# A change to a kernel

A Trainium2 kernel in Tile for eight cores. Each change is traced through the code before it is run; then its result is given, and at the end why.

## The inputs

From the reference program:

~~~python
D_MODEL = 2048
BATCH = 1
SEQ = 256
DEPTH = 1
CHUNK = 64
Q_BLOCK = 128
MIX_WIDTH = D_MODEL
EPS = 1e-6
MLA_HEADS = 8
MLA_Q_LORA = 512
MLA_KV_LORA = 256
MLA_NOPE = 128
MLA_ROPE = 64
MLA_V = 128
ROPE_BASE = 10000.0
SB_HEADS = 8
SB_DIM = 64
FOX_HEADS = 8
FOX_DIM = 64
IN_SIZES = (MLA_Q_LORA, MLA_KV_LORA, MLA_ROPE, 3 * SB_HEADS * SB_DIM, 3 * FOX_HEADS * FOX_DIM, FOX_HEADS)
IN_WIDTH = MLA_Q_LORA + MLA_KV_LORA + MLA_ROPE + 3 * SB_HEADS * SB_DIM + 3 * FOX_HEADS * FOX_DIM + FOX_HEADS
OUT_SIZES = (MLA_HEADS * MLA_V, SB_HEADS * SB_DIM, FOX_HEADS * FOX_DIM)
D_FF = 4 * D_MODEL
kernel_name = 'hybrid_mla_stickbreak_fox_block'
_drawn_inputs = setup_float32
def setup_float32(seed: int = 0) -> dict:
    key = jax.random.key(0)
    ks = jax.random.split(key, 20)
    n = jax.random.normal
    f32 = jnp.float32
    L, D = DEPTH, D_MODEL
    return {
        'x': n(ks[0], (BATCH, SEQ, D), f32),
        'c': n(ks[1], (BATCH, D), f32),
        'w_ada': n(ks[2], (L, D, 6 * D), f32) * (0.5 * D ** -0.5),
        'b_ada': n(ks[3], (L, 6 * D), f32) * 0.01,
        'norm_mix': 1.0 + 0.02 * n(ks[4], (L, D), f32),
        'w_in': n(ks[5], (L, D, IN_WIDTH), f32) * D ** -0.5,
        'q_norm': 1.0 + 0.02 * n(ks[6], (L, MLA_Q_LORA), f32),
        'w_uq': n(ks[7], (L, MLA_Q_LORA, MLA_HEADS * (MLA_NOPE + MLA_ROPE)), f32) * MLA_Q_LORA ** -0.5,
        'kv_norm': 1.0 + 0.02 * n(ks[8], (L, MLA_KV_LORA), f32),
        'w_ukv': n(ks[9], (L, MLA_KV_LORA, MLA_HEADS * (MLA_NOPE + MLA_V)), f32) * MLA_KV_LORA ** -0.5,
        'b_forget': 0.1 * n(ks[10], (L, FOX_HEADS), f32),
        'out_norm': 1.0 + 0.02 * n(ks[11], (L, MIX_WIDTH), f32),
        'w_out': n(ks[12], (L, MIX_WIDTH, D), f32) * MIX_WIDTH ** -0.5,
        'norm_ffn': 1.0 + 0.02 * n(ks[13], (L, D), f32),
        'w_ff1': n(ks[14], (L, D, D_FF), f32) * D ** -0.5,
        'w_ff2': n(ks[15], (L, D_FF, D), f32) * D_FF ** -0.5,
        'final_norm': 1.0 + 0.02 * n(ks[16], (D,), f32),
    }
def setup_float32(seed=0):
    import zlib
    import numpy as np
    out = dict(_drawn_inputs(seed))
    spreads = {}
    factors = {'b_ada': 2.997,
     'norm_mix': 8.0,
     'q_norm': 8.0,
     'kv_norm': 8.0,
     'b_forget': 8.0,
     'out_norm': 21.845,
     'norm_ffn': 16.76,
     'final_norm': 24.563}
    for name, (base, spread) in spreads.items():
        noise = np.random.default_rng([zlib.crc32(name.encode()), seed]).standard_normal(out[name].shape)
        drawn = base * np.exp(spread * noise) if base else spread * noise
        out[name] = __import__('jax').numpy.asarray(drawn.astype(out[name].dtype))
    for name, factor in factors.items():
        out[name] = (out[name] * factor).astype(out[name].dtype)
    return out
def setup_inputs():
    return {k: jnp.asarray(v).astype(jnp.bfloat16) for k, v in setup_float32(0).items()}
~~~

## The kernel

This version passes the check below.

~~~python
from contextlib import ExitStack
import numpy as np
import concourse.bass as bass
import concourse.tile as tile
from concourse import mybir
CORES = ("core_a", "core_b", "hbm")
BF = mybir.dt.bfloat16
F16 = mybir.dt.float16
F32 = mybir.dt.float32
ACT = mybir.ActivationFunctionType
OP = mybir.AluOpType
AX = mybir.AxisListType
ET = mybir.EngineType
EPS = 1e-6
NEG = -1e30
def input_shard_spec():
    return {
        "w_uq": (None, None, CORES),
        "w_ukv": (None, None, CORES),
        "w_out": (None, None, CORES),
        "norm_mix": (None, CORES),
        "norm_ffn": (None, CORES),
        "w_ff1": (None, None, CORES),
        "w_ff2": (None, CORES, None),
        "final_norm": (CORES,),
        "b_forget": (None, CORES),
    }
def rope_table():
    pos = np.arange(256, dtype=np.float32)
    inv = np.float32(10000.0) ** (-np.arange(0, 64, 2, dtype=np.float32) / np.float32(64))
    ang = pos[:, None] * inv[None, :].astype(np.float32)
    c, s = np.cos(ang).T, np.sin(ang).T
    return np.concatenate([c, c, s, s], axis=0).astype(np.float16)
def gate_rows():
    m = np.zeros((8, 128), np.float16)
    m[np.arange(8), 120 + np.arange(8)] = 1.0
    return m
def kernel(tc: tile.TileContext, ins: dict, outs: list) -> None:
    nc = tc.nc
    out = outs[0]
    V, S, G, T = nc.vector, nc.scalar, nc.gpsimd, nc.tensor
    table = nc.inline_tensor(rope_table())
    gates = nc.inline_tensor(gate_rows())
    def mm(o, lhsT, rhs, start, stop):
        return T.matmul(o, lhsT, rhs, start=start, stop=stop, skip_group_check=True)
    with ExitStack() as late:
        late.enter_context(tc.manual_schedule(engines={ET.SP, ET.PE, ET.Activation, ET.DVE, ET.Pool}))
        sp = late.enter_context(tc.sbuf_pool(name="sb", bufs=1))
        pp = late.enter_context(tc.psum_pool(name="ps", bufs=4))
        def sb(shape, dt, name):
            return sp.tile(shape, dt, name=name, tag=name)
        early = tc.sbuf_pool(name="early", bufs=1)
        ep = early.__enter__()
        def eb(shape, dt, name, tag=None, bufs=1):
            return ep.tile(shape, dt, name=name, tag=tag or name, bufs=bufs)
        def acc(name, shape=(128, 512), dt=F32):
            return pp.tile(list(shape), dt, name=name, tag="acc")
        def tmp(name, shape=(128, 512), dt=F32):
            return pp.tile(list(shape), dt, name=name, tag="tmp")
        S.preload_act_table_set("natural_log_exp_and_others")
        cb = sb([128, 16], BF, "cb")
        S.dma_start(out=cb[:], in_=ins["c"][0].rearrange("(p k) -> p k", k=16))
        wukv = sb([128, 2, 256], BF, "wukv")
        S.dma_start(out=wukv[:], in_=ins["w_ukv"][0].rearrange("(k p) n -> p k n", p=128))
        vr = sb([14, 128], BF, "vr")
        pid = nc.sync.partition_id()
        pid_v = nc.vector.partition_id()
        pid_g = nc.gpsimd.partition_id()
        chain = []
        def after(d, i):
            tc.add_manual_dep(d.ins, i.ins.name,
                              mybir.DependencyInfo(mybir.DependencyClass.Sync, mybir.DependencyReason.DATA),
                              reason="keeps the DMA queues free for an exchange")
        def ld(o, i, depth=4, hold=None):
            d = nc.sync.dma_start(out=o, in_=i)
            if len(chain) >= depth:
                after(d, chain[-depth])
            if hold is not None:
                after(d, hold)
            chain.append(d)
            return d
        xo = sb([128, 2, 256], BF, "xo")
        nc.sync.dma_start(out=xo[:], in_=ins["x"][0].rearrange("(t p) n -> p t n", p=128)[:, :, bass.ds(pid * 256, 256)])
        wada = ins["w_ada"][0].rearrange("(p k) n -> p k n", k=16)
        def ada_tile(blk):
            return eb([128, 16, 256], BF, f"wa{blk}", tag="wa", bufs=4)
        def ada_load(blk, k0=0, k1=16, step=4, **kw):
            for k in range(k0, k1, step):
                ld(wa[blk][:, k:k + step, :], wada[:, k:k + step, bass.ds(pid * 256 + blk * 2048, 256)], **kw)
        wa = {b: ada_tile(b) for b in (1, 0)}
        pid_s = nc.scalar.partition_id()
        bada = ins["b_ada"][0].rearrange("(b n) -> b n", b=6)
        for j in range(2):
            S.dma_start(out=vr[2 + 6 * j:8 + 6 * j, :], in_=bada[:, bass.ds(pid_s * 256 + j * 128, 128)])
        S.dma_start(out=vr[0:2, :], in_=ins["norm_mix"][0].rearrange("(k p) -> k p", p=128))
        for k0, k1 in ((0, 8), (8, 13), (13, 16)):
            for b in (1, 0):
                ada_load(b, k0, k1, k1 - k0, depth=99)
        win = ins["w_in"][0].rearrange("(r j p) n -> p j r n", p=128, j=2)
        wm = eb([128, 2, 8, 128], BF, "wm")
        for j in range(2):
            ld(wm[:, j, :, :], win[:, j, :, bass.ds(pid * 128 + ((pid + 1) >> 3) * 2888, 128)], depth=99)
        w3 = eb([128, 2, 8, 384], BF, "w3")
        wuq = sb([128, 4, 256], BF, "wuq")
        gsel = sb([128, 1], F16, "gsel")
        vr2 = sb([4, 128], BF, "vr2")
        gr = sb([8, 128], BF, "gr")
        V.memset(gr[:], 1.0)
        bfg = sb([128, 1], BF, "bfg")
        cs = sb([128, 256], F16, "cs")
        wo = sb([128, 16, 256], BF, "wo")
        w1 = sb([128, 8, 2, 1024], BF, "w1")
        w1src = ins["w_ff1"][0].rearrange("(r j p) n -> p r j n", p=128, j=2)
        w2a = sb([128, 8, 1024], BF, "w2a")
        w2src = ins["w_ff2"][0].rearrange("(k p) n -> p k n", p=128)
        def w2_load(dst, n):
            for k in (0, 2, 4, 6):
                ld(dst[:, k:k + 2, (n % 2) * 512:(n % 2) * 512 + 512], w2src[:, k:k + 2, n * 512:(n + 1) * 512])
        def w3_load(j, hold):
            for r0 in (0, 4):
                ld(w3[:, j, r0:r0 + 4, :], win[:, j, r0:r0 + 4, bass.ds(pid * 384 + 832, 384)], hold=hold)
                hold = None
        def loads_attention(hold):
            ld(wuq[:, :, 0:192], ins["w_uq"][0].rearrange("(k p) n -> p k n", p=128), hold=hold)
            nc.sync.dma_start(out=cs[:], in_=table[:, :])
            wa[2] = ada_tile(2)
            ada_load(2, 0, 12)
        def wo_load(b, hold=None):
            if b:
                ld(wo[b * 64 - 64:b * 64, 8:16, :],
                   ins["w_out"][0, 512 + b * 512:1024 + b * 512, :].rearrange("(r p) n -> p r n", p=64), hold=hold)
                return
            for r0 in (0, 4):
                ld(wo[:, r0:r0 + 4, :], ins["w_out"][0, r0 * 128:r0 * 128 + 512, :].rearrange("(r p) n -> p r n", p=128))
        def loads_rest(hold):
            ada_load(2, 12, 16, hold=hold)
            wo_load(0)
            wa[4] = ada_tile(4)
            ada_load(4)
            wo_load(1)
            wo_load(2)
            wa[3] = ada_tile(3)
            ada_load(3)
        def w1_load(j, rs, hold=None):
            for r in rs:
                ld(w1[:, r, j, :], w1src[:, r, j, :], hold=hold)
                hold = None
        def loads_ffn(hold):
            w1_load(0, range(5, 8), hold)
            w1_load(1, range(8))
            w2_load(w2a, 0)
            w2_load(w2a, 1)
        def select(t, pat, base, mul, op, f):
            G.affine_select(out=t, in_=t, pattern=pat, compare_op=op, fill=f, base=base, channel_multiplier=mul)
        def const(shape, dt, name, fill, sel=()):
            t = sb(shape, dt, name)
            G.memset(t[:], fill)
            for a in sel:
                select(t[:], *a)
            return t
        a2s = sb([128, 8, 256], F16, "a2s")
        V.memset(a2s[:], 0.0)
        eps = sb([128, 1], F32, "eps")
        V.memset(eps[:], EPS)
        one1 = sb([128, 1], F32, "one1")
        V.memset(one1[:], 1.0)
        ones = sb([128, 128], BF, "ones")
        V.memset(ones[:], 1.0)
        ident = const([128, 128], BF, "ident", 1.0, [([[-1, 128]], 0, 1, OP.is_equal, 0.0)])
        ident16 = sb([128, 128], F16, "ident16")
        V.tensor_copy(ident16[:], ident[:])
        ssx_all = sb([128, 8, 2], F32, "ssx_all")
        h_all = [sb([128, 8, 256], F16, f"h_all{j}") for j in range(2)]
        pg = sb([128, 8, 256], F16, "pg")
        ssp_all = sb([8, 256], F32, "ssp_all")
        a2r = sb([128, 8, 256], F16, "a2r")
        ob_all = sb([128, 8, 256], BF, "ob_all")
        oa_all = sb([128, 8, 256], BF, "oa_all")
        ss_all = sb([8, 256], F32, "ss_all")
        rs_all = [sb([128, 8, 256], BF, f"rs_all{h}") for h in range(2)]
        ss3_all = [sb([128, 8, 1], F32, f"ss3_all{h}") for h in range(2)]
        yfin = [sb([128, 8, 258], BF, f"yfin{h}") for h in range(2)]
        y_all = [t[:, :, 0:257] for t in yfin]
        fin = [t[:, :, 0:256] for t in yfin]
        shared = [ssx_all, *h_all, pg, ssp_all, a2r, ob_all, oa_all, ss_all, *rs_all, *ss3_all, *yfin]
        with tc.collective(replica_groups=[list(range(8))], sems=17, shared_outs=[t[:] for t in shared]) as cc:
            sems = list(cc.sems)
            def send(dst, src, repeat=None, rearrange=None):
                sem = sems.pop(0)
                inc = cc.remote_dma_broadcast_einops(dst, src, remote_sem=sem, repeat=repeat, rearrange=rearrange)
                cc.wait_inc(sem, inc, acquire=[dst])
            GATHER = "R p f -> S p R f"
            SCATTER = "R p S f -> S p R f"
            ssx = sb([128, 2], F32, "ssx")
            for t in range(2):
                xj = sb([128, 256], BF, f"xj{t}")
                V.scalar_tensor_tensor(out=xj[:], in0=xo[:, t, :], scalar=1.0, in1=xo[:, t, :], op0=OP.mult, op1=OP.mult,
                                       accum_out=ssx[:, t:t + 1])
            send(ssx_all[:], ssx[:], repeat=GATHER)
            identf = const([128, 128], F32, "identf", 1.0, [([[-1, 128]], 0, 1, OP.is_equal, 0.0)])
            nones = const([128, 128], BF, "nones", -1.0)
            mcaus = const([128, 128], BF, "mcaus", 0.0, [([[-1, 128]], 0, 1, OP.is_ge, NEG)])
            mchunk = const([128, 128], BF, "mchunk", 0.0)
            G.memset(mchunk[0:64, 64:128], NEG)
            mstrict = const([128, 128], BF, "mstrict", 0.0, [([[1, 128]], 0, -1, OP.is_gt, NEG)])
            nrev = const([128, 128], BF, "nrev", -1.0, [([[-1, 128]], 0, 1, OP.is_ge, 0.0)])
            ptri = sb([128, 256], F16, "ptri")
            G.memset(ptri[:], 1.0)
            select(ptri[:, 0:128], [[1, 128]], 0, -1, OP.is_ge, 0.0)
            ce = sb([128, 16], F32, "ce")
            S.activation(ce[:], cb[:], ACT.Exp, scale=-1.0)
            V.tensor_scalar_add(ce[:], ce[:], 1.0)
            V.reciprocal(ce[:], ce[:])
            ca = sb([128, 16], F16, "ca")
            V.tensor_mul(ca[:], ce[:], cb[:])
            mps = acc("mps")
            def mod_steps(k0, k1):
                for k in range(k0, k1):
                    for j in range(4):
                        mm(mps[:, j:j + 1], wa[1 - j // 2][:, k, (j % 2) * 128:(j % 2) * 128 + 128], ca[:, k:k + 1],
                           k == 0 and j == 0, k == 15)
            mod_steps(0, 8)
            rx = sb([128, 2], F32, "rx")
            V.reduce_sum(rx[:], ssx_all[:].rearrange("p r t -> p t r"), axis=AX.X)
            S.activation(rx[:], rx[:], ACT.Ln, scale=1.0 / 2048, bias=eps[:])
            S.activation(rx[:], rx[:], ACT.Exp, scale=-0.5)
            S.dma_start(out=gr[0:4, :], in_=ins["q_norm"][0].rearrange("(k p) -> k p", p=128))
            S.dma_start(out=gr[4:6, :], in_=ins["kv_norm"][0].rearrange("(k p) -> k p", p=128))
            S.dma_start(out=vr2[2:4, :], in_=ins["norm_ffn"][0].rearrange("(k p) -> k p", p=128))
            S.dma_start(out=bfg[:], in_=ins["b_forget"][:, :].to_broadcast([128, 1]))
            S.dma_start(out=gsel[:], in_=gates[bass.ds(pid_s, 1), :].rearrange("o p -> p o"))
            onorm = ins["out_norm"]
            S.dma_start(out=vr2[0:1, :], in_=onorm[:, bass.ds(pid_s * 128, 128)])
            S.dma_start(out=vr2[1:2, :].rearrange("o (a n) -> o a n", a=2),
                        in_=onorm[:, 1024:2048].rearrange("o (a n) -> o a n", a=2)[:, :, bass.ds(pid_s * 64, 64)])
            xs = sb([128, 2, 256], F16, "xs")
            for t in range(2):
                V.tensor_scalar(xs[:, t, :], xo[:, t, :], rx[:, t:t + 1], None, op0=OP.mult)
            xsp = tmp("xsp", (128, 1024), F16)
            for j in range(2):
                for t in range(2):
                    T.transpose(xsp[:, j * 256 + t * 128:j * 256 + (t + 1) * 128], xs[:, t, j * 128:(j + 1) * 128], ident16[:])
            xsT = sb([128, 2, 256], F16, "xsT")
            V.tensor_copy(xsT[:], xsp[:, 0:512].rearrange("p (j n) -> p j n", j=2))
            vtp = tmp("vtp", (128, 1024), BF)
            T.transpose(vtp[:, 0:14], vr[:], ident[0:14, 0:14])
            vc = sb([128, 14], F32, "vc")
            V.tensor_copy(vc[:], vtp[:, 0:14])
            def bcol(b):
                return vc[:, 2 + b:14:6]
            madd = sb([128, 4], F32, "madd")
            V.tensor_scalar(madd[:, 0:2], bcol(1), 1.0, None, op0=OP.add)
            V.tensor_copy(madd[:, 2:4], bcol(0))
            mmul = sb([128, 4], F32, "mmul")
            V.memset(mmul[:, 2:4], 1.0 / 64)
            V.tensor_scalar(mmul[:, 0:2], vc[:, 0:2], 1.0 / 64, None, op0=OP.mult)
            mod_steps(8, 16)
            modc = sb([128, 4], F32, "modc")
            V.tensor_add(modc[:], mps[:, 0:4], madd[:])
            V.tensor_mul(modc[:], modc[:], mmul[:])
            for j in range(2):
                ho = sb([128, 256], F16, f"ho{j}")
                last = V.tensor_scalar(ho[:], xsT[:, j, :], modc[:, j:j + 1], modc[:, 2 + j:3 + j], op0=OP.mult, op1=OP.add)
                send(h_all[j][:], ho[:], repeat=GATHER)
            rot = const([64, 128], BF, "rot", 0.0, [([[-1, 128]], 0, 1, OP.not_equal, 1.0),
                                                   ([[-1, 128]], 96, 1, OP.not_equal, 1.0)])
            select(rot[:, 64:128], [[-1, 64]], -32, 1, OP.not_equal, -1.0)
            twice = const([128, 128], BF, "twice", 0.0)
            for base in (0, 64, -64):
                select(twice[:], [[-1, 128]], base, 1, OP.not_equal, 1.0)
            fold = const([128, 64], BF, "fold", 0.0)
            for base in (0, 64):
                select(fold[:], [[-1, 64]], -base, 1, OP.not_equal, 1.0)
            blk = const([128, 128], BF, "blk", 0.0)
            G.memset(blk[0:64, 0:64], 1.0)
            G.memset(blk[64:128, 64:128], 1.0)
            ones8 = const([8, 128], F32, "ones8", 1.0)
            fones = const([128, 128], BF, "fones", 1.0)
            G.memset(fones[:, 0:64], 0.0)
            epsb = const([128, 1], F32, "epsb", EPS)
            G.memset(epsb[64:128, :], 0.0)
            tsel = sb([8, 130], F32, "tsel")
            G.memset(tsel[:], 0.0)
            G.memset(tsel[0:4, 0:1], 0.5)
            G.memset(tsel[0:6, 1:130], 1.0)
            G.memset(tsel[0:4, 1:130], 0.0)
            vb = const([128, 4, 128], BF, "vb", 0.0)
            w3_load(0, last)
            w3_load(1, None)
            warm = tmp("warm")
            for i in range(15):
                mm(warm[:, 0:256], ident16[:], a2s[:, 0, :], i == 0, i == 14)
            vtg = tmp("vtg", (128, 1024), BF)
            T.transpose(vtg[:, 0:8], gr[:], ident[0:8, 0:8])
            gc = sb([128, 8], F32, "gc")
            V.tensor_copy(gc[:], vtg[:, 0:8])
            gown = sb([128, 1], F32, "gown")
            V.tensor_copy(gown[:], gc[:, bass.ds(pid_v, 1)])
            xop = tmp("xop", (128, 1024), BF)
            for j in range(2):
                for t in range(2):
                    T.transpose(xop[:, j * 256 + t * 128:j * 256 + (t + 1) * 128], xo[:, t, j * 128:(j + 1) * 128], ident[:])
            xoT = sb([128, 2, 256], F32, "xoT")
            V.tensor_copy(xoT[:], xop[:, 0:512].rearrange("p (j n) -> p j n", j=2))
            nbf = sb([128, 1], F32, "nbf")
            V.tensor_scalar(nbf[:], bfg[:], -1.0, None, op0=OP.mult)
            KS = [(j, r) for j in range(2) for r in range(8)]
            pm = acc("pm")
            for k, (j, r) in enumerate(KS):
                mm(pm[:, 0:256], wm[:, j, r, :], h_all[j][:, r, :], k == 0, k == 15)
            pmb = sb([128, 256], F16, "pmb")
            last = V.tensor_scalar(pmb[:], pm[:, 0:256], gown[:], None, op0=OP.mult)
            send(pg[:], pmb[:], repeat=GATHER)
            loads_attention(last)
            sqp = sb([128, 256], BF, "sqp")
            S.square(sqp[:], pm[:, 0:256])
            p3 = [acc(f"p3{i}") for i in range(3)]
            p3.append(tmp("p3b"))
            def p3_step(k, i):
                j, r = KS[k]
                if i < 2:
                    mm(p3[i][:, 0:256], w3[:, j, r, i * 128:(i + 1) * 128], h_all[j][:, r, :], k == 0, k == 15)
                    return
                for t in range(2):
                    mm(p3[2 + t][:, 0:128], w3[:, j, r, 256:384], h_all[j][:, r, t * 128:(t + 1) * 128], k == 0, k == 15)
            vc2 = sb([128, 4], F32, "vc2")
            for k in range(12):
                if k == 2:
                    vtp2 = tmp("vtp2", (128, 1024), BF)
                    T.transpose(vtp2[:, 0:4], vr2[:], ident[0:4, 0:4])
                    V.tensor_copy(vc2[:], vtp2[:, 0:4])
                    sst = tmp("sst")
                    mm(sst[0:1, 0:256], ones[:, 0:1], sqp[:], True, True)
                    sso = sb([1, 256], F32, "sso")
                    S.copy(sso[:], sst[0:1, 0:256])
                    send(ssp_all[:], sso[:], repeat="R p f -> S (R p) f")
                for i in range(3):
                    p3_step(k, i)
            for i in range(3):
                for k in range(12, 16):
                    p3_step(k, i)
            G.tensor_scalar(wuq[:, :, 192:224], wuq[:, :, 160:192], -1.0, None, op0=OP.mult)
            G.tensor_copy(wuq[:, :, 224:256], wuq[:, :, 128:160])
            def put(eng, pid_e, i, half):
                rows = slice(64 * half, 64 * half + 64)
                dst = a2s[rows, bass.ds((pid_e * 6 + 2 * i + half) & 7, 1), :]
                return (V.tensor_copy if eng is V else S.copy)(dst, p3[i][rows, 0:256].unsqueeze(1))
            v0, v1 = put(V, pid_v, 0, 0), put(V, pid_v, 0, 1)
            s0, s1 = put(S, pid_s, 1, 0), put(S, pid_s, 1, 1)
            def put2(eng, pid_e, t, half):
                rows = slice(64 * half, 64 * half + 64)
                dst = a2s[rows, bass.ds((pid_e * 6 + 4 + half) & 7, 1), t * 128:(t + 1) * 128]
                return (V.tensor_copy if eng is V else S.copy)(dst, p3[2 + t][rows, 0:128].unsqueeze(1))
            v2, v3_ = put2(V, pid_v, 0, 0), put2(V, pid_v, 0, 1)
            s2, s3_ = put2(S, pid_s, 1, 0), put2(S, pid_s, 1, 1)
            by = ((v0, 0, 0), (v1, 1, 0), (s0, 0, 1), (s1, 1, 1), (v2, 0, 2), (v3_, 1, 2), (s2, 0, 3), (s3_, 1, 3))
            for n, (a, h, x) in enumerate(by):
                for b, g, y in by[:n]:
                    if h == g and (a.ins.engine != b.ins.engine):
                        tc.declare_no_dep(a.ins, b.ins, reason="six different slots")
            last = s2
            send(a2r[:], a2s[:], rearrange=SCATTER)
            loads_rest(last)
            TILES = ((0, 128), (128, 256))
            st = tmp("st")
            gt = acc("gt")
            rp = tmp("rp")
            kps = acc("kps")
            qps = acc("qps")
            vps = acc("vps")
            z = tmp("z")
            fs = tmp("fs")
            for t in range(2):
                mm(gt[:, t:t + 1], pg[:, 7, t * 128:(t + 1) * 128], gsel[:], t == 0, True)
            mm(gt[:, 256:512], rot[:], pg[0:64, 6, :], False, True)
            mm(st[:, 256:512], tsel[:, 2:130], ssp_all[:], True, True)
            for k in range(4):
                mm(rp[:, 0:256], wuq[:, k, 128:256], pg[:, k, :], k == 0, k == 3)
            fx = sb([128, 2], F32, "fx")
            V.tensor_scalar(fx[:], gt[:, 0:2], -64.0, nbf[:], op0=OP.mult, op1=OP.add)
            fa = sb([128, 2], F32, "fa")
            S.activation(fa[:], fx[:], ACT.Abs)
            S.activation(fa[:], fa[:], ACT.Exp, scale=-1.0)
            S.activation(fa[:], fa[:], ACT.Ln, bias=one1[:])
            rq = sb([128, 256], F16, "rq")
            rk = sb([128, 256], F16, "rk")
            V.tensor_mul(rk[:], gt[:, 256:512], cs[:])
            mm(kps[:, 256:512], twice[:], rk[:], True, True)
            for t in range(2):
                mm(st[:, 2 * t:2 * t + 2], ssp_all[:, t * 128:(t + 1) * 128], tsel[:, 0:2], False, True)
            for k in range(2):
                mm(kps[:, 0:256], wukv[:, k, 0:128], pg[:, 4 + k, :], False, k == 1)
            for t in range(2):
                for k in range(2):
                    mm(vps[:, t * 128:(t + 1) * 128], pg[:, 4 + k, t * 128:(t + 1) * 128], wukv[:, k, 128:256], k == 0 and t == 0, k == 1)
            for t in range(2):
                mm(z[:, 256 * t:256 * t + 128], ident[:], mstrict[:], t == 0, False)
            for k in range(4):
                mm(qps[:, 0:256], wuq[:, k, 0:128], pg[:, k, :], k == 0, k == 3)
            V.tensor_mul(rq[:], rp[:, 0:256], cs[:])
            rkb = sb([128, 256], F32, "rkb")
            S.activation(rkb[:], st[:, 256:512], ACT.Ln, scale=4096.0 / 256, bias=eps[:])
            S.activation(rkb[:], rkb[:], ACT.Exp, scale=-0.5)
            rc = sb([128, 4], F32, "rc")
            S.activation(rc[:], st[:, 0:4], ACT.Ln, scale=4096.0 / 256, bias=eps[:])
            S.activation(rc[:], rc[:], ACT.Exp, scale=-0.5)
            lf = sb([128, 2], F32, "lf")
            V.scalar_tensor_tensor(out=lf[:], in0=fx[:], scalar=0.0, in1=fa[:], op0=OP.max, op1=OP.add)
            lfh = sb([128, 2, 2], F16, "lfh")
            V.tensor_copy(lfh[:, 0, :], lf[:])
            rkk = sb([128, 256], F16, "rkk")
            V.tensor_copy(rkk[:], kps[:, 256:512])
            V.tensor_sub(lfh[:, 1, :], lf[:], lfh[:, 0, :])
            knT = sb([128, 256], F16, "knT")
            V.tensor_mul(knT[:], kps[:, 0:256], rkb[:])
            qnT = sb([128, 256], F16, "qnT")
            S.copy(qnT[:], qps[:, 0:256])
            def got(t, p):
                e = ((p + 2) >> 3, (p >> 2) + 1, (((p + 6) >> 3) & 1) + 2)[t % 3]
                return a2r[:, bass.ds(e + 4 * (t // 3), 1), :].squeeze(1)
            q3 = [sb([128, 256], F16, f"q3{i}") for i in range(2)]
            k3 = [sb([128, 256], F16, f"k3{i}") for i in range(2)]
            v3 = [sb([128, 256], F16, f"v3{i}") for i in range(2)]
            V.tensor_scalar(k3[0][:], got(1, pid_v), 32.0, None, op0=OP.mult)
            V.tensor_scalar(q3[0][:], got(0, pid_v), 16.0, None, op0=OP.mult)
            V.tensor_scalar(k3[1][:], got(4, pid_v), 32.0, None, op0=OP.mult)
            V.tensor_scalar(q3[1][:], got(3, pid_v), 16.0, None, op0=OP.mult)
            for i in range(2):
                G.tensor_copy(v3[i][:], got(3 * i + 2, pid_g))
            qsc = sb([128, 2], F32, "qsc")
            V.tensor_scalar(qsc[:], rc[:, 0:4:2], float(4096 * 192.0 ** -0.5), None, op0=OP.mult)
            vsc = sb([128, 4], F32, "vsc")
            V.tensor_scalar(vsc[:], rc[:], 64.0, None, op0=OP.mult)
            vm = sb([128, 2, 128], BF, "vm")
            for t in range(2):
                V.tensor_scalar(vm[:, t, :], vps[:, t * 128:(t + 1) * 128], vsc[:, 2 * t + 1:2 * t + 2], None, op0=OP.mult)
            mm(z[:, 0:256], k3[0][:, 0:128], q3[0][:], False, False)
            mm(z[:, 256:384], k3[0][:, 128:256], q3[0][:, 128:256], False, False)
            ms_ = tmp("msc")
            for t, (lo, n) in enumerate(TILES):
                qs = slice(t * 128, (t + 1) * 128)
                mm(ms_[:, lo + n - 128:lo + n], ident[:], mchunk[:], t == 0, False)
                mm(ms_[:, lo:lo + n], rq[:, qs], rkk[:, 0:n], False, False)
                mm(ms_[:, lo:lo + n], qnT[:, qs], knT[:, 0:n], False, True)
            for t, (lo, n) in enumerate(TILES):
                mm(fs[:, lo + n - 128:lo + n], ident[:], mcaus[:], t == 0, False)
            for i in range(2):
                f0, f1 = (lfh[:, i, t:t + 1].to_broadcast([128, 128]) for t in range(2))
                mm(fs[:, 0:128], f0, ptri[:, 0:128], False, False)
                mm(fs[:, 128:384], f0, ptri[:], False, False)
                mm(fs[:, 256:384], f1, ptri[:, 0:128], False, False)
            for t, (lo, n) in enumerate(TILES):
                mm(fs[:, lo:lo + n], q3[1][:, t * 128:(t + 1) * 128], k3[1][:, 0:n], False, True)
            vtok = acc("vtok", (128, 8, 64))
            for i in range(2):
                for t in range(2):
                    mm(vtok[:, 2 * i + t, :], v3[i][:, t * 128:(t + 1) * 128], fold[:], i + t == 0, True)
            def sm_max(sc, scale, name):
                mx = sb([128, 2], F32, name + "mx")
                for t, (lo, n) in enumerate(TILES):
                    V.reduce_max(mx[:, t:t + 1], sc[:, lo:lo + n], axis=AX.X)
                if scale is None:
                    V.tensor_scalar(mx[:], mx[:], -1.0, None, op0=OP.mult)
                else:
                    V.scalar_tensor_tensor(out=mx[:], in0=mx[:], scalar=-1.0, in1=scale[:], op0=OP.mult, op1=OP.mult)
                return mx
            def sm_exp(sc, mx, scale, name):
                pb = sb([128, 384], BF, name + "pb")
                for t, (lo, n) in enumerate(TILES):
                    S.activation(pb[:, lo:lo + n], sc[:, lo:lo + n], ACT.Exp, bias=mx[:, t:t + 1],
                                 scale=1.0 if scale is None else scale[:, t:t + 1])
                return pb
            def sm_t(pb, name):
                pt = tmp(name + "pt", (128, 1024), BF)
                for i in range(3):
                    T.transpose(pt[:, i * 128:(i + 1) * 128], pb[:, i * 128:(i + 1) * 128], ident[:])
                pT = sb([128, 384], BF, name + "pT")
                V.tensor_copy(pT[:], pt[:, 0:384])
                return pT
            last_op = [None]
            def weigh(o, v, w, first, final):
                mm(o[:, 0:256], v(0), w[:, 0:256], first, False)
                mm(o[:, 128:256], v(1), w[:, 256:384], False, final)
            def head_stat(o, l, onesm, name):
                so = sb([128, 256], BF, name + "so")
                S.square(so[:], o[:, 0:256])
                l2 = sb([128, 256], BF, name + "l2")
                rl = sb([128, 256], BF, name + "rl")
                V.tensor_scalar(rl[:], l[:, 0:256], EPS ** 0.5, None, op0=OP.mult)
                V.tensor_mul(l2[:], rl[:], rl[:])
                mm(o[:, 256:512], onesm[:], l2[:], False, False)
                mm(o[:, 256:512], onesm[:], so[:], False, True)
            def head_norm(o, n, gcol, name, **kw):
                rn = sb([128, 256], F32, name + "rn")
                S.activation(rn[:], o[:, 256:512], ACT.Ln, scale=1.0 / n, **kw)
                S.activation(rn[:], rn[:], ACT.Exp, scale=-0.5)
                oT = sb([128, 256], BF, name + "oT")
                last_op[0] = V.scalar_tensor_tensor(out=oT[:], in0=o[:, 0:256], scalar=gcol, in1=rn[:], op0=OP.mult, op1=OP.mult)
                return oT
            ze = sb([128, 384], F32, "ze")
            S.activation(ze[:], z[:, 0:384], ACT.Abs)
            S.activation(ze[:], ze[:], ACT.Exp, scale=-1.0)
            S.activation(ze[:], ze[:], ACT.Ln, bias=one1[:])
            mmx = sm_max(ms_, qsc, "m")
            mpb = sm_exp(ms_, mmx, qsc, "m")
            fmx = sm_max(fs, None, "f")
            fpb = sm_exp(fs, fmx, None, "f")
            spb = sb([128, 384], BF, "spb")
            V.scalar_tensor_tensor(out=spb[:], in0=z[:, 0:384], scalar=0.0, in1=ze[:], op0=OP.max, op1=OP.add)
            mp2 = acc("mp2")
            def mod_cols(lo, w):
                for i in range(2):
                    for k in range(16):
                        mm(mp2[:, lo + i:lo + i + 1], w[:, k, i * 128:i * 128 + 128], ca[:, k:k + 1], False, k == 15)
            def busy(n):
                for _ in range(n):
                    mm(mp2[:, 256:512], ident16[:], a2s[:, 0, :], False, True)
            mm(mp2[:, 256:512], ident16[:], a2s[:, 0, :], True, True)
            busy(5)
            mpT = sm_t(mpb, "m")
            mm(z[:, 0:384], nrev[:], spb[:], False, False)
            mm(z[:, 128:256], nones[:], spb[:, 256:384], False, True)
            for i in range(2):
                V.tensor_scalar(vb[:, 2 * i:2 * i + 2, i * 64:i * 64 + 64], vtok[:, 2 * i:2 * i + 2, :], 64.0, None, op0=OP.mult)
            fpT = sm_t(fpb, "f")
            ab = sb([128, 384], BF, "ab")
            S.activation(ab[:], z[:, 0:384], ACT.Exp)
            oa = acc("oa")
            ob = acc("ob")
            msums = tmp("msums")
            fsums = acc("fsums")
            weigh(oa, lambda t: vm[:, t, :], mpT, True, True)
            weigh(msums, lambda t: ones[:], mpT, True, True)
            busy(2)
            weigh(ob, lambda t: vb[:, t, :], ab, True, False)
            weigh(fsums, lambda t: fones[:], fpT, True, True)
            weigh(ob, lambda t: vb[:, 2 + t, :], fpT, False, True)
            head_stat(oa, msums, ones, "m")
            busy(2)
            head_stat(ob, fsums, blk, "b")
            oaT = head_norm(oa, 128, vc2[:, 0:1], "m")
            send(oa_all[:], oaT[:], repeat=GATHER)
            obT = head_norm(ob, 64, vc2[:, 1:2], "b", bias=epsb[:])
            send(ob_all[:], obT[:], repeat=GATHER)
            mod_cols(0, wa[2])
            mod_cols(2, wa[4])
            mod_cols(4, wa[3])
            busy(8)
            w1_load(0, range(5), hold=last_op[0])
            ga = sb([128, 2], F32, "ga")
            V.tensor_add(ga[:], mp2[:, 0:2], bcol(2))
            am = sb([128, 2], F32, "am")
            V.scalar_tensor_tensor(out=am[:], in0=mp2[:, 2:4], scalar=1.0, in1=bcol(4), op0=OP.add, op1=OP.add)
            V.tensor_mul(am[:], am[:], vc2[:, 2:4])
            gaa = sb([128, 2], F32, "gaa")
            V.tensor_mul(gaa[:], ga[:], am[:])
            yj = [sb([128, 257], BF, f"yj{j}") for j in range(2)]
            xoa = sb([128, 2, 256], F32, "xoa")
            for j in range(2):
                V.tensor_scalar(xoa[:, j, :], xoT[:, j, :], am[:, j:j + 1], None, op0=OP.mult)
            for j in range(2):
                V.tensor_add(yj[j][:, 256:257], mp2[:, 4 + j:5 + j], bcol(3)[:, j:j + 1])
            xp = [acc(f"xp{j}") for j in range(2)]
            for j in range(2):
                for r in range(8):
                    mm(xp[j][:, 0:256], wo[:, r, j * 128:(j + 1) * 128], oa_all[:, r, :], r == 0, False)
            x2T = sb([128, 2, 256], F32, "x2T")
            sq2 = sb([128, 2, 256], BF, "sq2")
            for j in range(2):
                for r in range(8):
                    mm(xp[j][:, 0:256], wo[:, 8 + r, j * 128:(j + 1) * 128], ob_all[:, r, :], False, r == 7)
                last = V.scalar_tensor_tensor(out=yj[j][:, 0:256], in0=xp[j][:, 0:256], scalar=gaa[:, j:j + 1],
                                              in1=xoa[:, j, :], op0=OP.mult, op1=OP.add)
                send(y_all[j], yj[j][:], repeat=GATHER)
            loads_ffn(last)
            for j in range(2):
                V.scalar_tensor_tensor(out=x2T[:, j, :], in0=xp[j][:, 0:256], scalar=ga[:, j:j + 1], in1=xoT[:, j, :],
                                       op0=OP.mult, op1=OP.add)
                S.square(sq2[:, j, :], x2T[:, j, :])
            early.__exit__(None, None, None)
            lp = late.enter_context(tc.sbuf_pool(name="late", bufs=1, reuse_waits="tile"))
            cur = [16448 + 8192]
            def lb(shape, dt, name, off=None):
                if off is None:
                    off = cur[0]
                    cur[0] += (int(np.prod(shape[1:])) * (4 if dt == F32 else 2) + 63) // 64 * 64
                return lp.tile(shape, dt, name=name, tag=name, offset=off)
            w2b = lb([128, 8, 1024], BF, "w2b", 0)
            wa[5] = lb([128, 16, 256], BF, "wa5", 16448)
            w2_load(w2b, 2)
            w2_load(w2b, 3)
            fnb = lb([128, 256], BF, "fnb")
            ld(fnb[:], ins["final_norm"][:].unsqueeze(0).to_broadcast([128, 256]))
            ada_load(5, 0, 8)
            ada_load(5, 8, 16)
            x3 = [lb([128, 256], F32, f"x3{h}") for h in range(2)]
            yf = [lb([128, 256], BF, f"yf{h}") for h in range(2)]
            j3 = [lb([128, 256], BF, f"j3{h}") for h in range(2)]
            uT = lb([128, 8, 256], BF, "uT")
            x2 = lb([128, 2, 256], F32, "x2")
            part = [lb([128, 8, 256], BF, f"part{h}") for h in range(2)]
            up = [(acc if f < 4 else tmp)(f"up{f}") for f in range(8)]
            def ff1(j, rs, fs_):
                for r in rs:
                    for f in fs_:
                        mm(up[f][:, 0:257], w1[:, r, j, f * 128:(f + 1) * 128], y_all[j][:, r, :], j + r == 0, (j, r) == (1, 7))
            F = range(8)
            ff1(0, range(3), F)
            ssr = sb([1, 256], F32, "ssr")
            for t in range(2):
                cols = slice(t * 128, (t + 1) * 128)
                for j in range(2):
                    mm(up[6 + t][0:1, 257:385], ones[:, 0:1], sq2[:, j, cols], False, j == 1)
                V.tensor_copy(ssr[:, cols], up[6 + t][0:1, 257:385])
            send(ss_all[:], ssr[:], repeat="R p f -> S (R p) f")
            for t in range(2):
                for j in range(2):
                    u = up[2 * t + j][:, 257:385]
                    mm(u, x2T[:, j, t * 128:(t + 1) * 128], identf[:], False, True)
                    V.tensor_copy(x2[:, t, j * 128:(j + 1) * 128], u)
            ff1(0, range(3, 8), F)
            rfb = sb([128, 2, 128], F32, "rfb")
            for i in range(2):
                mm(up[4 + i][:, 257:385], ones8[:], ss_all[:, i * 128:(i + 1) * 128], False, True)
            for i in range(2):
                S.activation(rfb[:, i, :], up[4 + i][:, 257:385], ACT.Ln, scale=1.0 / 2048, bias=eps[:])
            S.activation(rfb[:], rfb[:], ACT.Exp, scale=-0.5)
            rfb = rfb[:].rearrange("p i n -> p (i n)")
            ff1(1, range(4), F)
            bf = sb([128, 8], F32, "bf")
            uts = {}
            uts_ = [lb([128, 256], F32, f"ut{i}") for i in range(6)]
            for f in range(9):
                if f < 8:
                    ff1(1, range(4, 8), [f])
                    ut = uts_[f % 3]
                    V.tensor_mul(ut[:], up[f][:, 0:256], rfb)
                    V.tensor_copy(bf[:, f:f + 1], up[f][:, 256:257])
                    ur = uts_[3 + f % 3]
                    S.activation(ur[:], ut[:], ACT.Relu, bias=bf[:, f:f + 1])
                    uts[f] = ur
                if f > 0:
                    (V if f % 2 == 0 else G).tensor_mul(uT[:, f - 1, :], uts[f - 1][:], uts[f - 1][:])
            gmb = sb([128, 256], F32, "gmb")
            banks = [acc, tmp]
            def ff2_block(h, n, split=False):
                w, c = (w2a, w2b)[n // 2], (n % 2) * 512
                if not split:
                    fp = acc(f"fp{h}{n}")
                    for k in range(8):
                        mm(fp[:], uT[:, k, h * 128:(h + 1) * 128], w[:, k, c:c + 512], k == 0, k == 7)
                    src = fp[:].rearrange("p (s n) -> p s n", s=2)
                    V.tensor_copy(part[h][:, 2 * n:2 * n + 1, :], src[:, 0:1, :])
                    S.copy(part[h][:, 2 * n + 1:2 * n + 2, :], src[:, 1:2, :])
                    return
                for i in range(2):
                    fp = banks[i](f"fp{h}{n}{i}")
                    for k in range(8):
                        mm(fp[:, 0:256], uT[:, k, h * 128:(h + 1) * 128], w[:, k, c + i * 256:c + i * 256 + 256], k == 0, k == 7)
                    if i:
                        V.tensor_copy(part[h][:, 2 * n + i, :], fp[:, 0:256])
                    else:
                        S.copy(part[h][:, 2 * n + i, :], fp[:, 0:256])
            for h, n in ((0, 0), (1, 0), (0, 1), (1, 1), (0, 2), (0, 3)):
                ff2_block(h, n)
            send(rs_all[0][:], part[0][:], rearrange=SCATTER)
            ff2_block(1, 2)
            ff2_block(1, 3, True)
            send(rs_all[1][:], part[1][:], rearrange=SCATTER)
            gmp = tmp("gmp")
            for i in range(2):
                for k in range(16):
                    mm(gmp[:, i:i + 1], wa[5][:, k, i * 128:i * 128 + 128], ca[:, k:k + 1], i + k == 0, k == 15)
            gmc = sb([128, 2], F32, "gmc")
            V.tensor_add(gmc[:], gmp[:, 0:2], bcol(5))
            gmd = sb([128, 2, 128], F16, "gmd")
            for i in range(2):
                V.tensor_scalar(gmd[:, i, :], ident16[:], gmc[:, i:i + 1], None, op0=OP.mult)
            ss3 = [sb([128, 1], F32, f"ss3{h}") for h in range(2)]
            for h in range(2):
                rd = acc(f"rd{h}")
                for r in range(8):
                    mm(rd[:, 0:256], ident[:], rs_all[h][:, r, :], r == 0, r == 7)
                if h == 0:
                    mm(gmp[:, 256:512], ones[:], gmd[:].rearrange("p i n -> p (i n)"), False, True)
                    S.copy(gmb[:], gmp[:, 256:512])
                V.tensor_mul(x3[h][:], rd[:, 0:256], gmb[:])
                V.tensor_add(x3[h][:], x3[h][:], x2[:, h, :])
                S.activation(j3[h][:], x3[h][:], ACT.Square, accum_out=ss3[h][:])
                V.tensor_mul(yf[h][:], x3[h][:], fnb[:])
                send(ss3_all[h][:], ss3[h][:], repeat=GATHER)
                send(fin[h], yf[h][:], repeat=GATHER)
            def s3_of(h):
                s3 = sb([128, 1], F32, f"s3{h}")
                V.reduce_sum(s3[:], ss3_all[h][:], axis=AX.XY)
                S.activation(s3[:], s3[:], ACT.Ln, scale=1.0 / 2048, bias=eps[:])
                S.activation(s3[:], s3[:], ACT.Exp, scale=-0.5)
                return s3
            s3 = [s3_of(0)]
            for h in range(2):
                for i in range(4):
                    V.tensor_scalar(part[h][:, 2 * i:2 * i + 2, :], fin[h][:, 2 * i:2 * i + 2, :], s3[h][:], None, op0=OP.mult)
                    (nc.sync if i % 2 else S).dma_start(
                        out=out[0, h * 128:(h + 1) * 128, i * 512:(i + 1) * 512],
                        in_=part[h][:, 2 * i:2 * i + 2, :].rearrange("p r n -> p (r n)"))
                    if h == 0 and i == 1:
                        s3.append(s3_of(1))
~~~

## The check

Each version is built for the chip and then run in the instruction-level simulator with its race detector on. The run must end, and the outputs must be finite and agree with the reference within bounds. A version can fail by a data race, a semaphore race, a deadlock, NaN or inf, wrong values, a read of memory that it has not written, or a refusal by the build. The simulator fills memory that was never written with NaN and refuses most reads of bytes that still belong to an earlier tile. Tile gives a tile its slot at its first write; tiles of one tag take their slots in the order in which the code first writes them, while other ready work may be reordered; a deadlock over slots is found when the kernel is built.

## Change 1, to the kernel above

~~~diff
--- before.py
+++ after.py
@@ -140,13 +140,13 @@
             wo_load(1)
             wo_load(2)
             wa[3] = ada_tile(3)
-            ada_load(3)
+            ada_load(3, 0, 8)
         def w1_load(j, rs, hold=None):
             for r in rs:
                 ld(w1[:, r, j, :], w1src[:, r, j, :], hold=hold)
                 hold = None
         def loads_ffn(hold):
-            w1_load(0, range(5, 8), hold)
+            w1_load(0, range(2, 8), hold)
             w1_load(1, range(8))
             w2_load(w2a, 0)
             w2_load(w2a, 1)
@@ -385,14 +385,11 @@
             rq = sb([128, 256], F16, "rq")
             rk = sb([128, 256], F16, "rk")
             V.tensor_mul(rk[:], gt[:, 256:512], cs[:])
-            mm(kps[:, 256:512], twice[:], rk[:], True, True)
-            for t in range(2):
-                mm(st[:, 2 * t:2 * t + 2], ssp_all[:, t * 128:(t + 1) * 128], tsel[:, 0:2], False, True)
+            mm(rp[:, 256:512], twice[:], rk[:], False, True)
+            for t in range(2):
+                mm(gt[:, 8 + 2 * t:10 + 2 * t], ssp_all[:, t * 128:(t + 1) * 128], tsel[:, 0:2], False, True)
             for k in range(2):
-                mm(kps[:, 0:256], wukv[:, k, 0:128], pg[:, 4 + k, :], False, k == 1)
-            for t in range(2):
-                for k in range(2):
-                    mm(vps[:, t * 128:(t + 1) * 128], pg[:, 4 + k, t * 128:(t + 1) * 128], wukv[:, k, 128:256], k == 0 and t == 0, k == 1)
+                mm(kps[:, 0:256], wukv[:, k, 0:128], pg[:, 4 + k, :], k == 0, k == 1)
             for t in range(2):
                 mm(z[:, 256 * t:256 * t + 128], ident[:], mstrict[:], t == 0, False)
             for k in range(4):
@@ -402,14 +399,14 @@
             S.activation(rkb[:], st[:, 256:512], ACT.Ln, scale=4096.0 / 256, bias=eps[:])
             S.activation(rkb[:], rkb[:], ACT.Exp, scale=-0.5)
             rc = sb([128, 4], F32, "rc")
-            S.activation(rc[:], st[:, 0:4], ACT.Ln, scale=4096.0 / 256, bias=eps[:])
+            S.activation(rc[:], gt[:, 8:12], ACT.Ln, scale=4096.0 / 256, bias=eps[:])
             S.activation(rc[:], rc[:], ACT.Exp, scale=-0.5)
+            rkk = sb([128, 256], F16, "rkk")
+            V.tensor_copy(rkk[:], rp[:, 256:512])
             lf = sb([128, 2], F32, "lf")
             V.scalar_tensor_tensor(out=lf[:], in0=fx[:], scalar=0.0, in1=fa[:], op0=OP.max, op1=OP.add)
             lfh = sb([128, 2, 2], F16, "lfh")
             V.tensor_copy(lfh[:, 0, :], lf[:])
-            rkk = sb([128, 256], F16, "rkk")
-            V.tensor_copy(rkk[:], kps[:, 256:512])
             V.tensor_sub(lfh[:, 1, :], lf[:], lfh[:, 0, :])
             knT = sb([128, 256], F16, "knT")
             V.tensor_mul(knT[:], kps[:, 0:256], rkb[:])
@@ -432,8 +429,6 @@
             vsc = sb([128, 4], F32, "vsc")
             V.tensor_scalar(vsc[:], rc[:], 64.0, None, op0=OP.mult)
             vm = sb([128, 2, 128], BF, "vm")
-            for t in range(2):
-                V.tensor_scalar(vm[:, t, :], vps[:, t * 128:(t + 1) * 128], vsc[:, 2 * t + 1:2 * t + 2], None, op0=OP.mult)
             mm(z[:, 0:256], k3[0][:, 0:128], q3[0][:], False, False)
             mm(z[:, 256:384], k3[0][:, 128:256], q3[0][:, 128:256], False, False)
             ms_ = tmp("msc")
@@ -442,6 +437,9 @@
                 mm(ms_[:, lo + n - 128:lo + n], ident[:], mchunk[:], t == 0, False)
                 mm(ms_[:, lo:lo + n], rq[:, qs], rkk[:, 0:n], False, False)
                 mm(ms_[:, lo:lo + n], qnT[:, qs], knT[:, 0:n], False, True)
+            for t in range(2):
+                for k in range(2):
+                    mm(vps[:, t * 128:(t + 1) * 128], pg[:, 4 + k, t * 128:(t + 1) * 128], wukv[:, k, 128:256], k == 0 and t == 0, k == 1)
             for t, (lo, n) in enumerate(TILES):
                 mm(fs[:, lo + n - 128:lo + n], ident[:], mcaus[:], t == 0, False)
             for i in range(2):
@@ -451,6 +449,8 @@
                 mm(fs[:, 256:384], f1, ptri[:, 0:128], False, False)
             for t, (lo, n) in enumerate(TILES):
                 mm(fs[:, lo:lo + n], q3[1][:, t * 128:(t + 1) * 128], k3[1][:, 0:n], False, True)
+            for t in range(2):
+                V.tensor_scalar(vm[:, t, :], vps[:, t * 128:(t + 1) * 128], vsc[:, 2 * t + 1:2 * t + 2], None, op0=OP.mult)
             vtok = acc("vtok", (128, 8, 64))
             for i in range(2):
                 for t in range(2):
@@ -503,28 +503,27 @@
             S.activation(ze[:], ze[:], ACT.Ln, bias=one1[:])
             mmx = sm_max(ms_, qsc, "m")
             mpb = sm_exp(ms_, mmx, qsc, "m")
-            fmx = sm_max(fs, None, "f")
-            fpb = sm_exp(fs, fmx, None, "f")
             spb = sb([128, 384], BF, "spb")
             V.scalar_tensor_tensor(out=spb[:], in0=z[:, 0:384], scalar=0.0, in1=ze[:], op0=OP.max, op1=OP.add)
+            fmx = sm_max(fs, None, "f")
             mp2 = acc("mp2")
-            def mod_cols(lo, w):
+            def mod_cols(lo, w, mp2=mp2, k0=0, k1=16):
                 for i in range(2):
-                    for k in range(16):
+                    for k in range(k0, k1):
                         mm(mp2[:, lo + i:lo + i + 1], w[:, k, i * 128:i * 128 + 128], ca[:, k:k + 1], False, k == 15)
-            def busy(n):
-                for _ in range(n):
-                    mm(mp2[:, 256:512], ident16[:], a2s[:, 0, :], False, True)
-            mm(mp2[:, 256:512], ident16[:], a2s[:, 0, :], True, True)
-            busy(5)
+            def busy(n, mp2=mp2, start=False):
+                for i in range(n):
+                    mm(mp2[:, 256:512], ident16[:], a2s[:, 0, :], start and i == 0, True)
+            busy(6, start=True)
             mpT = sm_t(mpb, "m")
             mm(z[:, 0:384], nrev[:], spb[:], False, False)
             mm(z[:, 128:256], nones[:], spb[:, 256:384], False, True)
+            ab = sb([128, 384], BF, "ab")
+            S.activation(ab[:], z[:, 0:384], ACT.Exp)
+            fpb = sm_exp(fs, fmx, None, "f")
             for i in range(2):
                 V.tensor_scalar(vb[:, 2 * i:2 * i + 2, i * 64:i * 64 + 64], vtok[:, 2 * i:2 * i + 2, :], 64.0, None, op0=OP.mult)
             fpT = sm_t(fpb, "f")
-            ab = sb([128, 384], BF, "ab")
-            S.activation(ab[:], z[:, 0:384], ACT.Exp)
             oa = acc("oa")
             ob = acc("ob")
             msums = tmp("msums")
@@ -544,9 +543,11 @@
             send(ob_all[:], obT[:], repeat=GATHER)
             mod_cols(0, wa[2])
             mod_cols(2, wa[4])
-            mod_cols(4, wa[3])
-            busy(8)
-            w1_load(0, range(5), hold=last_op[0])
+            mp4 = tmp("mp4")
+            busy(12, mp4, True)
+            mod_cols(0, wa[3], mp4, 0, 8)
+            ada_load(3, 8, 16, hold=last_op[0])
+            w1_load(0, range(2))
             ga = sb([128, 2], F32, "ga")
             V.tensor_add(ga[:], mp2[:, 0:2], bcol(2))
             am = sb([128, 2], F32, "am")
@@ -558,8 +559,6 @@
             xoa = sb([128, 2, 256], F32, "xoa")
             for j in range(2):
                 V.tensor_scalar(xoa[:, j, :], xoT[:, j, :], am[:, j:j + 1], None, op0=OP.mult)
-            for j in range(2):
-                V.tensor_add(yj[j][:, 256:257], mp2[:, 4 + j:5 + j], bcol(3)[:, j:j + 1])
             xp = [acc(f"xp{j}") for j in range(2)]
             for j in range(2):
                 for r in range(8):
@@ -567,11 +566,17 @@
             x2T = sb([128, 2, 256], F32, "x2T")
             sq2 = sb([128, 2, 256], BF, "sq2")
             for j in range(2):
+                if j == 1:
+                    mod_cols(0, wa[3], mp4, 8, 16)
+                    for i in range(2):
+                        V.tensor_add(yj[i][:, 256:257], mp4[:, i:i + 1], bcol(3)[:, i:i + 1])
+                    send(y_all[0], yj[0][:], repeat=GATHER)
                 for r in range(8):
                     mm(xp[j][:, 0:256], wo[:, 8 + r, j * 128:(j + 1) * 128], ob_all[:, r, :], False, r == 7)
                 last = V.scalar_tensor_tensor(out=yj[j][:, 0:256], in0=xp[j][:, 0:256], scalar=gaa[:, j:j + 1],
                                               in1=xoa[:, j, :], op0=OP.mult, op1=OP.add)
-                send(y_all[j], yj[j][:], repeat=GATHER)
+                if j == 1:
+                    send(y_all[1], yj[1][:], repeat=GATHER)
             loads_ffn(last)
             for j in range(2):
                 V.scalar_tensor_tensor(out=x2T[:, j, :], in0=xp[j][:, 0:256], scalar=ga[:, j:j + 1], in1=xoT[:, j, :],
~~~

### Trace

1. The diff, hunk by hunk.
   - `loads_rest`: `ada_load(3)` becomes `ada_load(3, 0, 8)`, so only k 0..7 of `wa[3]` load there. `loads_ffn` takes `w1` rows 2..7 of j=0.
   - `twice` product moves from `kps[:, 256:512]` to `rp[:, 256:512]`. The four statistics columns move from `st[:, 0:4]` to `gt[:, 8:12]`. `kps` gets its own start. The `vps` products leave this place.
   - `rc` reads `gt[:, 8:12]` and `rkk` reads `rp[:, 256:512]`, earlier on the Vector engine.
   - `vm` moves after the `fs` products; `vps` products move after `ms_`.
   - `fmx` follows `spb`; `ab` precedes `fpb`; `mod_cols` gains a target and a range, `busy` a target and a `start`.
   - New PSUM tile `mp4` (tag `tmp`), `mod_cols` on `wa[3]` in two halves, second half of `wa[3]` loaded with a hold, `w1_load(0, range(2))`.
   - Last column of `yj` written inside the j==1 trip; `send(y_all[0], ...)` moved there.

2. Are all bytes of `wa[3]` and `w1` loaded before they are read? `ada_load(3, 0, 8)` writes k 0..3 and 4..7. `ada_load(3, 8, 16, hold=...)` writes k 8..11 and 12..15. The first `mod_cols(0, wa[3], mp4, 0, 8)` reads k 0..7. The second, `mod_cols(0, wa[3], mp4, 8, 16)`, stands later in the code than both loads, so the dependency exists. For j=0, `w1` gets r 0..1 and then 2..7; j=1 gets 0..7. All 16 blocks are covered once.

3. Can the hold make a cycle on the sync queue? `hold=last_op[0]` is the `oT` write of the "b" head, which needs no later load. After it come the two `wa[3]` loads, two `w1` loads, then `loads_ffn(last)`, whose hold is the `yj[1]` write. That write follows the last products of `xp[1]`, which on TensorE come after the second `mod_cols`, which needs the `wa[3]` loads already ahead on the queue. Every edge points backwards, so no cycle exists.

4. Does `rp[:, 256:512]` accumulate on garbage? The loop `mm(rp[:, 0:256], wuq[:, k, 128:256], ..., k == 0, k == 3)` runs first; at k=0 its start clears the written-bits of the whole 2 KiB bank for all four quadrants (M=128), as the Trainium skill's PSUM page states for `first_mm`. Columns 256..511 thus have clear bits, and `mm(rp[:, 256:512], twice[:], rk[:], False, True)` overwrites them. The readers `rq` (0:256) and `rkk` (256:512) both stand after it, and Tile serialises two engines on one bank of a tensor. The value is the one formerly in `kps`.

5. Does `gt[:, 8:12]` survive? `mm(gt[:, t:t + 1], ..., t == 0, True)` clears the bank at t=0; t=1 writes column 1; the `rot` product writes 256..511 without start. Then t=0 writes columns 8,9 and t=1 writes 10,11 with start False onto clear bits: overwrite, M=128, all partitions. `fx` and `rk` read `gt` earlier in the code, so the write is ordered behind them, and `rc` behind the write. The column order (q, kv per t) agrees with `rc[:, 0:4:2]` and `vsc[:, 2 * t + 1:2 * t + 2]`.

6. Is `kps` now started? Formerly the `twice` product cleared the bank; now `k == 0` does, at `kps[:, 0:256]`. k=1 adds. Columns 256..511 have no reader left: `knT` reads 0:256 only. `st` still starts through `mm(st[:, 256:512], ..., True, True)`, and `rkb` is its single reader.

7. Tag `acc`, four slots, in first-write order: `mps` 0, `pm` 1, `p30` 2, `p31` 3, `p32` 0, `gt` 1, `kps` 2, `qps` 3, `vps` 0, `vtok` 1, `mp2` and `oa` on 2 and 3, `ob` 0, `fsums` 1, then `xp0`, `xp1`. `vtok` needs `gt` finished: `rc` on ScalarE precedes it and depends on nothing after. `ob` needs `vm`, written on the Vector engine before the maxima. `vm` waits for `vps`, which follows `ms_` on TensorE; `ms_` needs `rq`, `rkk`, `knT` and `qnT`, all ahead of `vm`. `ga` and `am` read `mp2[:, 0:4]` and wait only on the first two `mod_cols`. No cycle.

8. Tag `tmp`, in first-write order: `st`, `rp`, `z`, `msc`, `fs`, `mpt`, `fpt`, `msums`, `mp4`, `up4`, `up5`, `up6`, `up7`. `fs` waits for `rkb`. `mpt` waits for `rq` and `rkk`. `fpt` holds the transposes of `fpb`, which ScalarE writes behind `ab`, the last reader of `z`. `mp4` is first written on TensorE behind the `fpt` transposes, which wait for `fpb` and so for `fmx`. `up7` waits for the two `yj` column adds. Each awaited reader stands before the waiter.

9. Do the reordered softmax lines block each other? ScalarE: `ze`, `mpb`, `ab`, `fpb`. Vector: `mmx`, `spb`, `fmx`, copy of `mpT`, `vb`, copy of `fpT`. TensorE: six fillers, `mpT` transposes, the two `z` products, `fpT` transposes. `ab` waits for the `z` products, which wait for `spb`, which waits for `ze`. `fpb` waits for `fmx`, which needs only `fs`. The chain ends.

10. Does `mp4` sum correctly across its split? `busy(12, mp4, True)` has start on its first product only, at columns 256..511, clearing the bank. `mod_cols` k=0 overwrites column 0, then column 1; k=1..7 add. The `xp` starts between lie in other banks, and nothing with start touches this one. k=8..15 add on set bits. The fillers read `a2s`, memset and then filled, finite, and their columns are never read.

11. Is `yj` whole at each send? `yj[0][:, 0:256]` is written in trip j=0; in trip 1 the loop over i writes column 256 of both tiles, then `send(y_all[0], yj[0][:], ...)`. After `yj[1][:, 0:256]` the second send follows. Sends keep number and order, so the semaphores popped are the same. The block-3 values agree: `mp4[:, i:i + 1]` with `bcol(3)[:, i:i + 1]`.

12. Can the late pool overwrite `wa[3]` before its second half is read? That read is printed before `early.__exit__`, and the late pool is opened with `reuse_waits="tile"`. Growth in SBUF is nil; the fifth `wa` tile still takes the first one's slot after `mod_steps`.

13. Weighing: no fault was found. The riskiest new access is the add of k 8..15 into `mp4`, held open across other work; it is closed by the single start in `busy(12, mp4, True)` and the load placed ahead of its reader. The forecast is a pass.

Verdict before the run: it passes the check (chance of passing: 90 in 100).

### Result

The version passed the check.

## Why change 1 passed

A near version read memory that it had not written, or went out of bounds:

~~~text
concourse.bass_interp.WorkerFailure: Worker process crashed during simulation: 1 (exit code 1), 2 (exit code 1), 3 (exit code 1), 4 (exit code 1), 5 (exit code 1), 6 (exit code 1), 7 (exit code 1), 8 (exit code 1)
Worker 1 raised RuntimeError: Attempt to read data for psum tensor vps_544 (id: 19) accessed memory that's potentially conflicting with
- p32_438 (line 57, id: 10)
(The other workers' errors are in this exception's `raised`, and on stderr.)
~~~

From that version to this one:

~~~diff
--- before.py
+++ after.py
@@ -430,6 +430,4 @@
             V.tensor_scalar(vsc[:], rc[:], 64.0, None, op0=OP.mult)
             vm = sb([128, 2, 128], BF, "vm")
-            for t in range(2):
-                V.tensor_scalar(vm[:, t, :], vps[:, t * 128:(t + 1) * 128], vsc[:, 2 * t + 1:2 * t + 2], None, op0=OP.mult)
             mm(z[:, 0:256], k3[0][:, 0:128], q3[0][:], False, False)
             mm(z[:, 256:384], k3[0][:, 128:256], q3[0][:, 128:256], False, False)
@@ -452,4 +450,6 @@
             for t, (lo, n) in enumerate(TILES):
                 mm(fs[:, lo:lo + n], q3[1][:, t * 128:(t + 1) * 128], k3[1][:, 0:n], False, True)
+            for t in range(2):
+                V.tensor_scalar(vm[:, t, :], vps[:, t * 128:(t + 1) * 128], vsc[:, 2 * t + 1:2 * t + 2], None, op0=OP.mult)
             vtok = acc("vtok", (128, 8, 64))
             for i in range(2):
~~~

The place that could most easily have broken is the move of `vps`. Its products now stand after the `ms_` products, so the scaling into `vm`, which reads `vps[:, t * 128:(t + 1) * 128]`, has to move below them as well. It does: the loop `V.tensor_scalar(vm[:, t, :], ...)` stands after the `fs` products and before `vtok`, so all four `vps` products precede it in the code.

The near version left that loop directly after `vm = sb(...)`, ahead of the first `vps` product. No earlier write existed to order the read. By the check's rule a tile takes its slot at its first write, so `vps` owned nothing there.

The message fits this: the read for `vps_544` accessed memory potentially conflicting with `p32_438`. Counting tag `acc` in first-write order (`mps`, `pm`, `p30`, `p31`, `p32`, `gt`, `kps`, `qps`, `vps`, four slots) puts `p32` and `vps` in the same slot. The two versions differ only in where the `vm` loop stands.

The other moves hold too. The `k == 0` start on `rp[:, 0:256]` clears the written-bits, not the data, of the whole bank before the `twice` product lands in columns 256 to 511, as the Trainium skill's PSUM page states.

On a chip. No chip run of this version is shown, and a pass in the simulator leaves that open.

The trace in hindsight. The forecast was right. Step 7 came nearest to the deciding point: it put `vps` in the slot `p32` had held, and it said `vm` waits for `vps`. It did not say outright that the moved loop must stand below the first `vps` product, and step 13 named the `mp4` sum as riskiest instead. The pass settles, in the simulator, the doubts over the split `mp4` accumulation, the new columns in `rp` and `gt`, the slot order and the held loads. No step rested on left-out lines.

To carry over. When a change moves the products that first write a PSUM tile to a later place, check that each reader of the tile moved below them too: a read printed earlier has no producer and meets the slot's former tile, or memory that was never written if the slot had none.
